# A change to a kernel

A Trainium2 kernel in raw Bass. Each change is traced through the code before it is run; then its result is given, and at the end why.

## The inputs

From the reference program:

~~~python
D_MODEL = 1024
BATCH = 1
SEQ = 512
DEPTH = 2
HEAD_DIM = 64
BLOCK = 128
DIFF_HEADS = 6
DIFF_QK_DIM = HEAD_DIM // 2
DIFF_V_DIM = HEAD_DIM
DIFF_WIDTH = DIFF_HEADS * DIFF_V_DIM
GMLP_GROUPS = 4
GMLP_GROUP_DIM = 64
GMLP_WIDTH = GMLP_GROUPS * GMLP_GROUP_DIM
CHUNK = 128
SWA_HEADS = 6
SWA_KV_HEADS = 2
SWA_GROUP = SWA_HEADS // SWA_KV_HEADS
SWA_WIDTH = SWA_HEADS * HEAD_DIM
WINDOW = 128
MIX_WIDTH = DIFF_WIDTH + GMLP_WIDTH + SWA_WIDTH
IN_SIZES = (DIFF_HEADS * 2 * DIFF_QK_DIM, DIFF_HEADS * 2 * DIFF_QK_DIM, DIFF_WIDTH,
            GMLP_WIDTH, GMLP_WIDTH,
            SWA_WIDTH, SWA_KV_HEADS * HEAD_DIM, SWA_KV_HEADS * HEAD_DIM)
IN_WIDTH = 384 + 384 + 384 + 256 + 256 + 384 + 128 + 128
D_FF = ((-(-8 * D_MODEL // 3) + 255) // 256) * 256
PLE_DIM = 256
N_ATTN_HEADS = DIFF_HEADS + SWA_HEADS
ALIBI_MAX_EXP = 8.0
EPS = 1e-6
NEG_INF = -1e30
RET_HEADS = 4
RET_DK = 128
RET_DV = 128
RET_CHUNK = 128
RET_THETA = 10000.0
DIL_HEADS = 8
DIL_DH = 64
def setup_inputs(seed=0):
    out = dict(first_inputs(seed))
    for name, value in second_inputs(seed + 1).items():
        if name != "x":
            out[name + "_2"] = value
    return out
def setup_inputs(seed=0):
    import zlib
    import numpy as np
    out = dict(_drawn_inputs(seed))
    spreads = {}
    factors = {'lam_q2': 6.723,
     'gmlp_ln_b': 4.587,
     'swa_sinks': 5.18,
     'g_ple_gate': 3.877,
     'ffn_pre_norm_2': 4.539,
     'gla_b_a_2': 5.654,
     'ffn_post_norm_2': 4.741}
    for name, (base, spread) in spreads.items():
        noise = np.random.default_rng([zlib.crc32(name.encode()), seed]).standard_normal(out[name].shape)
        drawn = base * np.exp(spread * noise) if base else spread * noise
        out[name] = __import__('jax').numpy.asarray(drawn.astype(out[name].dtype))
    for name, factor in factors.items():
        out[name] = (out[name] * factor).astype(out[name].dtype)
    return out
~~~

## The kernel

This version passes the check below. Parts that the changes do not touch are left out, as marked.

~~~python
import math
from contextlib import ExitStack
import numpy as np
import concourse.bass as bass
from concourse import mybir
F32 = mybir.dt.float32
F32R = mybir.dt.float32r
I32 = mybir.dt.int32
ACT = mybir.ActivationFunctionType
ALU = mybir.AluOpType
AX = mybir.AxisListType
P = 128
D = 1024
S = 512
KT = D // P
TB = S // P
# ... lines 17 to 22 left out
PLAIN, PAIRS_ST = 10, 17
BLOCK = UNIT // 2
A11, A12, S1, S3, S2, S4, A22 = range(7)
B11, T1, T2, B21, B22, T3, T4 = range(7)
# ... lines 27 to 40 left out
HALF = (slice(0, S // 2), slice(S // 2, S))
# ... lines 42 to 50 left out
def linears():
    out = []
    for l in range(LAYERS):
        out += [(f"a_in{l}", 18, 18, 16 if l else 8), (f"a_out{l}", 8, 0, 9), (f"a_ffn_in{l}", PLAIN, PLAIN + PAIRS_ST, 16),
                (f"a_ffn_out{l}", FT, 0, FT), (f"a_ple_up{l}", 2, 0, 0), (f"a_gate{l}", 8, 11, 8)]
    for l in range(LAYERS):
        n, cat = ((28, 8), (25, 8))[l]
        out += [(f"b_pre_in{l}", PLAIN, PLAIN + PAIRS_ST, 8 if l else 16), (f"b_pre_out{l}", FT, 0, FT),
                (f"b_mix_in{l}", n, n, 8), (f"b_mix_out{l}", 8, 0, cat),
                (f"b_post_in{l}", PLAIN, PLAIN + PAIRS_ST, 8), (f"b_post_out{l}", FT, 0, FT)]
# ... lines 61 to 89 left out
def program(nc, x_in, p_in, weights, cols_in, gmlp_in, dist_in, ident_in, rotary_in,
# ... lines 91 to 93 left out
    with ExitStack() as ctx:
# ... lines 95 to 103 left out
        x = sb("x", [P, KT, S])
        mvh = sb("mvh", [P, KT, S], F32R)
        mvl = sb("mvl", [P, KT, S], F32R)
        big, big_r = sb_shared("big", [P, 28, S], F32R, F32)
        y, y_r = sb_shared("y", [P, KT, S], F32R, F32)
# ... lines 109 to 112 left out
        scr, scr_r = sb_shared("scr", [P, 10, S], F32R, F32)
# ... lines 114 to 116 left out
        rstd_b = sb("rstd_b", [P, S])
        diag = sb("diag", [P, TB, P])
        small = sb("small", [P, 400])
        g1, u1, s1 = scr[:, 0:2, :], scr[:, 2:4, :], scr[:, 4:6, :]
        sq = scr[:, 6:10, :]
        scaled, expo = y[:, 0:4, :], y[:, 4:8, :]
        comb, ptile, onorm = scr[:, 0:2, :], scr[:, 2:4, :], scr[:, 4:6, :]
        def diff_probs(e):
            return big[:, 20 + 4 * e:24 + 4 * e, :]
        def window_probs(e):
            return scr[:, 3:10:3, :] if e else scr[:, 0:3, :]
        def diff_squares(t):
            return scr[:, 6, :] if t < 2 else big[:, 21, :]
# ... lines 130 to 132 left out
        gtmp = scr[:, 7:9, :]
        swapped, dil_out, ret_normal, ret_gated = scr[:, 0:2, :], scr[:, 4:8, :], scr[:, 0:2, :], scr[:, 8:10, :]
# ... lines 135 to 161 left out
        bank_free = sem("bank_free")
# ... lines 163 to 171 left out
        silu_done, hidden_ready = sem("silu_done"), sem("hidden_ready")
# ... lines 173 to 206 left out
        st_sum, st_hi, st_lo = sem("st_sum"), sem("st_hi"), sem("st_lo")
        st_prod, st_copy, st_u = sem("st_prod"), sem("st_copy"), sem("st_u")
# ... lines 209 to 238 left out
        def gla_normal(h):
            return scr[:, (0, 2, 8, 4)[h]:(0, 2, 8, 4)[h] + 2, :].rearrange("p a c -> p (a c)")
# ... lines 241 to 262 left out
        FIRST = [sum(a + b for a, b in WORK[:n]) for n in range(len(WORK) + 1)]
        UNIT_SLOT, UNIT_EARLY = {}, {}
        for s in range(9, 18):
            last = 8 * (s - 8) - 1
            UNIT_SLOT[s] = max(n for n in range(SLOTS) if FIRST[n] <= last and sum(WORK[n]))
# ... lines 268 to 281 left out
        OUT_TILES = ((0, "d0"), (1, "d1"), (3, "g0"), (4, "g1"), (2, "d2"))
        A_ORDER = ["d0", "d1", "w0", "g0", "g1", "w1", "d2", "w2", "w3"]
# ... lines 284 to 306 left out
        PT_ACT = [sum(pt_by_act(q) for q in range(p + 1)) for p in range(PAIRS)]
# ... lines 308 to 328 left out
        B_FIRST = [sum(a + b for a, b in B_WORK[:n]) for n in range(len(B_WORK) + 1)]
# ... lines 330 to 371 left out
        for n in NORM:
            if n in SPLIT_POST:
                parts = [(k, None) for k in range(SPLIT_FROM)] + [(k, h) for h in (0, 1) for k in range(SPLIT_FROM, KT)]
            elif n in SPLIT_PRE or n == "final":
# ... lines 376 to 383 left out
        def part(half):
            return slice(0, S) if half is None else HALF[half]
# ... lines 386 to 392 left out
        def summed_by_pe(name, half):
            if (name, half) == ("final", 1):
                return 3
            return KT - DIRECT.get(name, KT)
# ... lines 397 to 413 left out
        FFN = {n: FT * i for i, n in enumerate(("a_ffn_in0", "a_ffn_in1", "b_pre_in0", "b_post_in0", "b_pre_in1",
# ... lines 415 to 417 left out
        class Pairs:
            def __init__(self, name):
                L, i = lin[name], ffn_no(name)
                self.u0, self.e0, self.i = L.u0, L.e0, i
                self.f0 = FFN[name] + PLAIN // 2
                self.g0 = L.e0 + PLAIN
                self.sum0, self.hi0, self.lo0 = 4 * PAIRS_ST * i, (7 * PAIRS_ST + 4) * i, (7 * PAIRS_ST + 4) * i
                self.prod0, self.copy0, self.u_0 = (7 * PAIRS_ST + 3) * i, 3 * PAIRS_ST * i, PAIRS_ST * i
                self.slot0 = L.u0 + PLAIN
                self.form0 = 7 * i
                self.loads0 = (16 * ((PAIRS_ST + 1) // 2) * i, 16 * (PAIRS_ST // 2) * i)
                m = 4 if name[0] == "a" else 0
                wide = lambda t: t.rearrange("p a (b c) -> p (a b) c", c=S // 2)
                late = [wide(t[:, m + j:m + j + 2, :]) for t in (mvh, mvl) for j in (0, 2)]
                def homes(y, big, scr):
                    ys = [wide(y[:, 2 * j:2 * j + 2, :]) for j in range(1, 4)]
                    tail = [wide(big[:, FT + 2 * j:FT + 2 * j + 2, :]) for j in range(3)]
                    return {B11: ys[0], T3: ys[1], T1: ys[2], B21: tail[0], B22: tail[1], T2: tail[2],
                            T4: wide(scr[:, 6:8, :])}
                self.full, self.low = homes(y, big, scr), homes(y_r, big_r, scr_r)
                tabs = [tab_r[:, 1024 * j:1024 * (j + 1)].rearrange("p (a c) -> p a c", c=S // 2) for j in range(2)]
                pair = lambda t: t.rearrange("p (s a) (b c) -> p s (a b) c", s=2, c=S // 2)
                self.normal = [pair(y[:, 2:6, :]), pair(big[:, FT:FT + 4, :])]
                self.high = {B11: wide(scr_r[:, 8:10, :]), T1: tabs[0], T2: tabs[1]}
                self.high.update(zip((B21, B22, T3, T4), late))
            def block(self, of, form, n=1):
                at = (2 * (self.slot0 % RING) + form) % 8
                return of[:, at // 2:(at + n + 1) // 2, :].rearrange("p a b -> p (a b)")[
                    :, at % 2 * BLOCK:at % 2 * BLOCK + n * BLOCK]
            def hi(self, form, n=1):
                return self.block(w_hi, form, n)
            def lo(self, form, n=1):
                return self.block(w_lo, form, n)
            def sum(self, form, n=1):
                return self.block(w_sum, form, n)
            def raw(self, p, row, half):
                return w_raw[:, (self.slot0 + 2 * (p % 2) + row) % RING, half * BLOCK:(half + 1) * BLOCK]
            def chain_bank(self, p):
                return banks[4 if p % 2 else 6]
            def side_bank(self, p):
                return banks[5 if p % 2 else 7]
        def pair_loop(eng, first, last, body):
            with eng.Fori(0, (last - first) // 2) as t:
                for j in range(2):
                    body(t, first + j)
            if (last - first) % 2:
                body(0, last - 1)
        parted = scr[:, 2:4, :]
        fifth = scr[:, 4, :].rearrange("p (a c) -> p a c", c=S // 2)
        DOWN_BEFORE = {"b_mix_in0": "b_pre_out0", "b_mix_in1": "b_pre_out1", "b_pre_in1": "b_post_out0"}
        def hidden_slot(name):
            return 0 if name[0] == "a" else 4
        Z_AT = {(4, 1): (0, 1), (5, 0): (2, 3)}
        EXP_AT, LN_AT, LOG_AT = (5, 0), (6, 0), (6, 0)
        SUM_AT = {(7 + h, 0): h for h in range(GLA_H)}
        KEY_AT = {(8 + h, 1): h for h in range(GLA_H)}
        GV_AT = {(10 + i, 0): i for i in range(8)}
        KV_AT = {(12 + 2 * h, 1): (h, 0) for h in range(GLA_H)}
        KV_AT.update({(13 + 2 * h, 0): (h, 1) for h in range(GLA_H)})
        O_AT = {(13 + 2 * h, 1): (h, 0) for h in range(GLA_H)}
        O_AT.update({(14 + 2 * h, 0): (h, 1) for h in range(GLA_H)})
        STATS_AT = {(14 + 2 * h, 1): h for h in range(GLA_H)}
        NORM_AT = {(15 + 2 * h, 0): h for h in range(GLA_H)}
        TURN_AT = {(18, 1): 0, (20, 1): 1, (22, 1): 2, (24, 0): 3}
        GATED0 = 2 * LAYERS + RET_H
        block = ctx.enter_context(nc.Block())
        @block.sync
        def _(sp):
            def load(u, slot):
                return sp.dma_start(w_raw[:, slot, :], weights[bass.ds(u, 1), :, :].rearrange("u p n -> p (u n)"))
            sp.dma_start(cols[:, :], cols_in).then_inc(cols_loaded, 16)
            for u in range(RING):
                load(u, u).then_inc(w_loaded[u], 16)
                for k in ((0,), (1,), (2, 3), (4, 5, 6, 7))[u]:
                    sp.dma_start(x[:, k, :], x_in[:, k, :]).then_inc(x_loaded[k], 16)
            sp.dma_start(ident[:, :], ident_in).then_inc(consts, 16)
            def plain(c0, c1, w0, after=None):
                for c in range(c0, min(c0 + RING, c1)) if after else ():
                    p = PAIRS_ST - 1 - (PAIRS_ST - 1 - (c - c0) // 2) % 2
                    if (c - c0) % 2:
                        sp.wait_ge(st_lo, after.lo0 + 7 * (p + 1) + 2)
                    else:
                        sp.wait_ge(st_sum, after.sum0 + 4 * (p + 1))
                    load(w0 + c, c % RING).then_inc(w_loaded[c % RING], 16)
                c0 += RING if after else 0
                turns = (c1 - c0) // RING
                if turns:
                    with sp.Fori(0, turns) as t:
                        for j in range(RING):
                            sp.wait_ge(w_lo_ready, t * RING + c0 - RING + j + 1)
                            load(t * RING + w0 + c0 + j, (c0 + j) % RING).then_inc(w_loaded[(c0 + j) % RING], 16)
                for c in range(c0 + turns * RING, c1):
                    sp.wait_ge(w_lo_ready, c - RING + 1)
                    load(w0 + c, c % RING).then_inc(w_loaded[c % RING], 16)
            def pairs(name):
                L, st = lin[name], Pairs(name)
                def load_row(t, p, row):
                    slot = (st.slot0 + 2 * (p % 2) + row) % RING
                    load(t * 4 + L.w0 + PLAIN + 2 * p + row, slot).then_inc(st_loaded[p % 2][row], 16)
                for p in range(2):
                    sp.wait_ge(w_lo_ready, L.u0 + PLAIN - RING + 2 * p + 2)
                    load_row(0, p, 0)
                    load_row(0, p, 1)
                def body(t, p):
                    if p == 2:
                        sp.wait_ge(st_lo, st.lo0 + 5)
# ... lines 524 to 530 stand in the diff
                pair_loop(sp, 4, PAIRS_ST, body)
            c0, after = RING, None
            for name in [n for n in lin if in_pairs(n)]:
                L = lin[name]
                before = Pairs(after) if after else None
                plain(c0, L.u0 + PLAIN, L.w0 - L.u0, before)
                pairs(name)
                c0, after = L.u0 + PLAIN, name
            plain(c0, UNITS, lin[after].w0 - lin[after].u0 + 2 * FT - PLAIN, Pairs(after))
            for half in range(2):
                for k in range(0, KT, 2):
                    sp.wait_ge(y_ready, KT * half + k + 2)
                    sp.dma_start(y_out[:, k:k + 2, HALF[half]], y[:, k:k + 2, HALF[half]]).then_inc(out_stored, 16)
            sp.wait_ge(out_stored, 16 * KT)
        @block.gpsimd
        def _(pool):
            def split(u, slot, pieces=1):
                pool.wait_ge(w_hi_ready, u + 1)
                for i in range(pieces):
                    at = slice(i * UNIT // pieces, (i + 1) * UNIT // pieces)
                    last = nc.gpsimd.tensor_tensor(w_lo[:, slot, at], w_raw[:, slot, at],
                                                   w_hi[:, slot, at].bitcast(F32), ALU.subtract)
                last.then_inc(w_lo_ready, 1)
            def split_by_dve(n):
                pool.wait_ge(lo_by_dve, n)
                nc.gpsimd.memset(small[:, 312 + n % 8:313 + n % 8], 0.0).then_inc(w_lo_ready, 1)
                done[0] += 1
            def split_in_pieces():
                split(done[0], done[0] % RING, 2)
                done[0] += 1
            done = [0]
            def splits(until):
                u0 = done[0]
# ... lines 564 to 739 left out
        def _(act):
# ... lines 741 to 748 left out
            def square(name, i, src):
                if name in SPLIT_POST:
                    ge(act, sq_used, USED[name] + min(i - 3, RING))
                elif name == "final":
                    if i % KT >= RING:
                        act.wait_ge(sq_used, used(name, i - 3))
                elif name not in SPLIT_PRE:
                    ge(act, sq_used, USED[name] + i - 3)
                elif i % KT >= RING:
# ... lines 758 to 766 left out
            def moving_from_x(name, gain):
                L = lin[name]
                gate = name.startswith("a_gate")
                after_ffn = DOWN_BEFORE.get(name)
# ... lines 771 to 848 left out
                    square(name, k, x[:, k, :])
                for k in range(KT - 1):
                    after_unit(out, 0, k)
                    squared(k)
                act.wait_ge(mixed_free, l + 1)
                for k in range(RING):
                    moved(k)
                after_unit(out, 0, KT - 1)
                for k in range(RING, KT):
                    moved(k)
                squared(KT - 1)
            def ffn_in(name):
                L, st = lin[name], Pairs(name)
                def silu(s):
                    act.wait_ge(bank_free, L.e0 + s + 1)
                    ring = (s // 2) % 2
                    nc.scalar.activation(s1[:, ring, :], g1[:, ring, :], ACT.Silu).then_inc(silu_done, 1)
                def form_high(form):
                    order = (B11, T1, T2, T3, B22, B21, T4)
                    act.wait_ge(form_sum, st.form0 + order.index(form) + 1)
                    nc.scalar.activation(st.high[form], st.full[form], ACT.Copy).then_inc(form_hi, 1)
                def high(form, src, more=1):
                    nc.scalar.activation(st.hi(form), src, ACT.Copy).then_inc(st_hi, more)
                def raw_high(t, p, form, row, half, more=1):
                    act.wait_ge(st_loaded[p % 2][row], t * 16 + st.loads0[p % 2] + 16 * (p // 2 + 1))
                    high(form, st.raw(p, row, half), more)
                def sum_high(t, q, form, more=1):
                    act.wait_ge(st_sum, t * 8 + st.sum0 + 4 * q + (S1, S2, S4, S3).index(form) + 1)
                    high(form, st.sum(form), more)
                def product_done(t, p, n):
                    act.wait_ge(st_prod, t * 14 + st.prod0 + 7 * p + n)
                def fifth_copy(t, p):
                    product_done(t, p, 2)
# ... lines 882 to 890 stand in the diff
                    nc.scalar.activation(mvh[:, hidden_slot(name) + i, :], big[:, i, :], ACT.Copy).then_inc(mv_hi, 1)
# ... lines 892 to 903 stand in the diff
                        form_high(T4)
                    else:
                        sum_high(t, p, S3)
                    if q < PAIRS_ST:
                        raw_high(t, q, A11, 0, 0)
                    if p:
# ... lines 910 to 922 stand in the diff
                        sum_high(t, q, S2)
                        product_done(t, p, 5)
                        raw_high(t, q, A12, 0, 1)
# ... lines 926 to 936 stand in the diff
                        down_cast(1)
                def first_high(form, n, more=1):
                    act.wait_ge(st_sum, st.sum0 + n)
                    high(form, st.sum(form), more)
                for s in range(PLAIN - RING):
                    after_unit(L, 0, s)
                    if s % 2 == 0:
                        silu(s)
                    if s == 4:
                        form_high(B11)
                    if s == 5:
                        form_high(T1)
                        form_high(T2)
                act.wait_ge(unit_done, L.u0 + PLAIN - 3)
                raw_high(0, 0, A11, 0, 0, 2)
                silu(PLAIN - 4)
                act.wait_ge(unit_done, L.u0 + PLAIN - 2)
                first_high(S1, 1)
                first_high(S3, 2)
                silu(PLAIN - 2)
                first_high(S2, 3, 2)
                raw_high(0, 0, A12, 0, 1)
                first_high(S4, 4)
                act.wait_ge(unit_done, L.u0 + PLAIN)
                form_high(B21)
                form_high(B22)
                period(0, 0)
                period(0, 1)
                pair_loop(act, 2, PAIRS_ST - 2, period)
                period(0, PAIRS_ST - 2)
                period(0, PAIRS_ST - 1)
            def down_high(in_name, i):
                c, st = lin[in_name].u0 + PLAIN + i, Pairs(in_name)
                act.wait_ge(st_prod, st.prod0 + 7 * (PAIRS_ST - 1) + (5, 7, 7, 10)[i])
                weight_hi(c % RING, 16 * (c // RING + 1))
            def ffn_out(name, in_name, tail=0):
                L, f0, slot0 = lin[name], FFN[in_name], hidden_slot(name)
                def cast(t, s):
                    act.wait_ge(hidden_ready, t * RING + f0 + s + 1)
# ... lines 976 to 1127 left out
            def silus(L, tiles, unit=None):
                act.wait_ge(bank_free, L.e0 + (tiles[-1] if unit is None else unit) + 1)
                for m in tiles:
                    nc.scalar.activation(big[:, m, :], big[:, m, :], ACT.Silu).then_inc(mixer_gates, 1)
            def beside_gla(at):
                for b in Z_AT.get(at, ()):
                    act.wait_ge(z_done, b + 1)
                    chain(nc.scalar.activation(scr[:, 4 + b, :], banks[4 + b][:, :], ACT.Abs))
                for b in range(TB):
                    if at == EXP_AT:
                        chain(nc.scalar.activation(scr[:, 4 + b, :], scr[:, 4 + b, :], ACT.Exp, scale=-1.0))
                    if at == LN_AT:
                        nc.scalar.activation(scr[:, 4 + b, :], scr[:, 4 + b, :], ACT.Ln, bias=1.0).then_inc(z_soft, 1)
# ... lines 1141 to 1283 left out
        def _(dve):
# ... lines 1285 to 1354 left out
            def enter_halves(name, gain, norm, update, beside):
                L = lin[name]
                low_weights(L.u0 + 1)
                def low(k, half):
                    at = part(half)
                    dve.wait_ge(mv_hi, L.m0 + KT * half + k + 1)
                    nc.vector.scalar_tensor_tensor(out=mvl[:, k, at], in0=x[:, k, at], scalar=col(gain, k),
                                                   in1=mvh[:, k, at].bitcast(F32), op0=ALU.mult,
                                                   op1=ALU.subtract).then_inc(mv_lo, 1)
                for half in range(2):
                    spread_ready(norm, half)
                    for k in range(KT + 1):
# ... lines 1367 to 1370 left out
                        if k:
                            low(k - 1, half)
# ... lines 1373 to 1390 left out
            def enter_mixed(l):
                L, gain, mixed = lin[f"b_post_in{l}"], f"b_post{l}", add_mix(l)
                def low(k):
                    dve.wait_ge(mv_hi, L.m0 + k + 1)
                    nc.vector.scalar_tensor_tensor(out=mvl[:, k, :], in0=x[:, k, :], scalar=col(gain, k),
                                                   in1=mvh[:, k, :].bitcast(F32), op0=ALU.mult,
                                                   op1=ALU.subtract).then_inc(mv_lo, 1)
                for k in range(KT - 1):
                    mixed(k)
                low(0)
                low(1)
                mixed(KT - 1)
                for k in range(2, KT):
                    low(k)
            def ffn_in(name):
                L, f0, st = lin[name], FFN[name], Pairs(name)
                def unit(s):
                    ring = (s // 2) % 2
                    dve.wait_ge(unit_done, L.u0 + s + 1)
                    dst = (g1 if s % 2 == 0 else u1)[:, ring, :]
                    nc.vector.tensor_tensor(dst, banks[LIN[s % 4]][:, :], rstd_b[:, :], ALU.mult).then_inc(bank_free, 1)
                    if s % 2:
                        dve.wait_ge(silu_done, f0 + s // 2 + 1)
                        dve.wait_ge(bank_free, L.e0 + s + 1)
                        nc.vector.tensor_tensor(big[:, s // 2, :], s1[:, ring, :], u1[:, ring, :],
                                                ALU.mult).then_inc(hidden_ready, 1)
                def normal(k):
                    out = st.normal[k // 4][:, :, k % 4, :]
                    last = nc.vector.scalar_tensor_tensor(
                        out=out, in0=x[:, k, :].rearrange("p (a c) -> p a c", c=S // 2),
                        scalar=col(name[:-1].replace("a_ffn_in", "a_pre_ffn").replace("_in", "") + name[-1], k),
                        in1=banks[BCAST][:, :].rearrange("p (a c) -> p a c", c=S // 2), op0=ALU.mult, op1=ALU.mult)
# ... lines 1423 to 1427 left out
                def form_low(form):
                    order = (B11, T1, T2, B21, B22, T3, T4)
                    dve.wait_ge(form_hi, st.form0 + order.index(form) + 1)
                    nc.vector.tensor_tensor(st.low[form], st.full[form], st.high[form].bitcast(F32),
                                            ALU.subtract).then_inc(form_lo, 1)
                def low(form, src, more, n=1):
                    nc.vector.tensor_tensor(st.lo(form, n), src, st.hi(form, n).bitcast(F32),
                                            ALU.subtract).then_inc(st_lo, more)
                def high_ready(t, q, n):
                    dve.wait_ge(st_hi, t * 14 + st.hi0 + 7 * q + n)
                def summed(t, q, form, a, b):
                    nc.vector.tensor_tensor(st.sum(form), a, b, ALU.add).then_inc(st_sum, 1)
                def sum_ready(t, q, n):
                    dve.wait_ge(st_sum, t * 8 + st.sum0 + 4 * q + n)
                def product_done(t, p, n):
                    dve.wait_ge(st_prod, t * 14 + st.prod0 + 7 * p + n)
                def first_sum(t, q):
                    dve.wait_ge(st_loaded[q % 2][1], t * 16 + st.loads0[q % 2] + 16 * (q // 2 + 1))
                    summed(t, q, S1, st.raw(q, 1, 0), st.raw(q, 1, 1))
                def second_sum(t, q):
                    sum_ready(t, q, 1)
                    summed(t, q, S2, st.sum(S1), st.raw(q, 0, 0))
                def fourth_sum(t, q):
                    sum_ready(t, q, 2)
                    summed(t, q, S4, st.sum(S2), st.raw(q, 0, 1))
                def third_sum(t, q):
                    summed(t, q, S3, st.raw(q, 0, 0), st.raw(q, 1, 0))
                def hidden(t, p):
                    product_done(t, p + 1, 3)
                    dve.wait_ge(silu_done, t * 2 + st.f0 + p + 1)
                    dve.wait_ge(st_u, t * 2 + st.u_0 + p + 1)
                    dst = big[:, bass.ds(t * 2 + PLAIN // 2 + p, 1), :].rearrange("p a b -> p (a b)")
                    nc.vector.scalar_tensor_tensor(out=dst, in0=st.chain_bank(p)[:, :], scalar=-1.0,
                                                   in1=g1[:, p % 2, :], op0=ALU.mult,
                                                   op1=ALU.mult).then_inc(hidden_ready, 1)
                def down_low(i):
                    dve.wait_ge(mv_hi, lin[name.replace("in", "out")].m0 + i + 1)
                    at = hidden_slot(name) + i
                    nc.vector.tensor_tensor(mvl[:, at, :], big[:, i, :], mvh[:, at, :].bitcast(F32),
                                            ALU.subtract).then_inc(mv_lo, 1)
                def last_half(t, p):
                    product_done(t, p, 7)
                    chained = st.chain_bank(p)
                    nc.vector.tensor_tensor(chained[:, S // 2:S], chained[:, 0:S // 2], fifth[:, p % 2, :],
                                            ALU.add).then_inc(st_u, 1)
# ... lines 1473 to 1478 stand in the diff
                        product_done(t, p, 2)
                        first_sum(t, q)
                    else:
                        down_low(0)
# ... lines 1483 to 1496 stand in the diff
                            high_ready(t, q, 4)
                            low(A22, st.raw(p, 1, 1), 2)
                        high_ready(t, q, 6)
                        low(A12, st.raw(q, 0, 1), 1)
                    else:
                        low(S3, st.sum(S3), 2)
                        down_low(2)
                        down_low(3)
                    if p == 0:
# ... lines 1506 to 1512 stand in the diff
                    if p:
                        last_half(t, p)
                    if more:
                        third_sum(t, q)
                        high_ready(t, q, 7)
                        low(S2, st.sum(S2, 2), 2, 2)
                def tail():
                    for s in range(4):
                        unit(s)
                    for k in range(KT):
                        normal(k)
                        if k == 1:
                            unit(4)
                    full = st.full
                    dve.wait_ge(dve_chain, chain.n)
                    nc.vector.tensor_tensor(full[T1], full[B11], full[T3], ALU.subtract).then_inc(form_sum, 1)
                    unit(5)
                    dve.wait_ge(form_sum, st.form0 + 2)
                    nc.vector.scalar_tensor_tensor(out=full[T2], in0=full[T1], scalar=-1.0, in1=full[B22], op0=ALU.mult,
                                                   op1=ALU.subtract).then_inc(form_sum, 1)
                    nc.vector.tensor_tensor(full[T3], full[B22], full[T3], ALU.subtract).then_inc(form_sum, 3)
                    dve.wait_ge(form_sum, st.form0 + 3)
                    nc.vector.scalar_tensor_tensor(out=full[T4], in0=full[T2], scalar=-1.0, in1=full[B21], op0=ALU.mult,
                                                   op1=ALU.subtract).then_inc(form_sum, 1)
                    unit(6)
                    form_low(B11)
                    form_low(T1)
                    unit(7)
                    high_ready(0, 0, 2)
                    low(A11, st.raw(0, 0, 0), 2)
                    first_sum(0, 0)
                    third_sum(0, 0)
# ... lines 1545 to 1548 left out
                    summed(0, 0, S4, st.sum(S2), st.raw(0, 0, 1))
                    high_ready(0, 0, 4)
                    low(S1, st.sum(S1, 2), 2, 2)
                    unit(8)
                    high_ready(0, 0, 7)
                    low(A12, st.raw(0, 0, 1), 1)
                    high_ready(0, 0, 8)
                    low(S2, st.sum(S2, 2), 2, 2)
                    unit(9)
                    for form in (B21, B22, T3, T4):
# ... lines 1559 to 1561 left out
                    pair_loop(dve, 2, PAIRS_ST - 2, period)
                    period(0, PAIRS_ST - 2)
                    period(0, PAIRS_ST - 1)
                    hidden(0, PAIRS_ST - 1)
# ... lines 1566 to 1601 left out
            def mixer_slot(n):
# ... lines 1603 to 1619 left out
                else:
                    h, jt = r // TB, r % TB
                    w = S - jt * P
# ... lines 1623 to 1627 left out
                    nc.vector.tensor_tensor(y[:, 4 * (h % 2) + jt, 0:w], banks[4 + r % 2][:, 0:w],
                                            tab[:, h * S:h * S + w], ALU.mult).then_inc(ret_decayed, 1)
# ... lines 1630 to 1688 left out
            def attention_slot(l, n):
# ... lines 1690 to 1752 left out
                elif n < len(GROUPS):
# ... lines 1754 to 1856 left out
            def beside_gla(at):
                if at == LOG_AT:
                    for b in range(TB):
                        dve.wait_ge(z_soft, b + 1)
                        nc.vector.scalar_tensor_tensor(out=scr[:, b, :], in0=banks[4 + b][:, :], scalar=0.0,
                                                       in1=scr[:, 4 + b, :], op0=ALU.min,
                                                       op1=ALU.subtract).then_inc(log_a, 1)
                if at in SUM_AT:
# ... lines 1865 to 1867 left out
                    nc.vector.tensor_copy(dec, banks[1][:, GLA_CHUNK - 1:S:GLA_CHUNK])
# ... lines 1869 to 1876 left out
                if at in KEY_AT:
                    h = KEY_AT[at]
                    dve.wait_ge(gsc_done, h + 1)
                    nc.vector.tensor_tensor(scr[:, 4 + h, :].rearrange("p (b c) -> p b c", c=P),
# ... lines 1881 to 2077 left out
        def _(pe):
# ... lines 2079 to 2145 left out
            def halves(norm, product):
                for half in range(2):
                    for i in range(SPLIT_FROM, KT):
                        for k in range(KT):
                            last = product(i, k, half)
# ... lines 2151 to 2248 left out
                        if i == 3:
                            last.then_inc(mv_free, 1)
                    last.then_inc(unit_done, 1)
                    paired_units(name)
                    return
                if beside is None and units is None:
                    rest(L, body, RING)
                    return
                for s in range(RING, units or L.n):
                    if s >= done:
                        body(0, s)
                    if beside is not None:
                        beside(s)
            def paired_units(name):
                L, st = lin[name], Pairs(name)
                def product(t, p, bank, weight, n_hi, n_lo, form, begin, more=1):
                    if p == 0:
                        order = (B11, T1, T2, B21, B22, T3, T4)
                        pe.wait_ge(form_hi, st.form0 + order.index(form) + 1)
                        pe.wait_ge(form_lo, st.form0 + order.index(form) + 1)
                    pe.wait_ge(st_hi, t * 14 + st.hi0 + 7 * p + n_hi)
                    high, low = st.high[form], st.low[form]
                    for k in range(4):
                        w = st.hi(weight)[:, k * P:(k + 1) * P]
                        nc.tensor.matmul(bank, w, high[:, k, :], start=(begin and k == 0), stop=False,
                                         skip_group_check=True)
                        nc.tensor.matmul(bank, w, low[:, k, :], start=False, stop=False, skip_group_check=True)
                    pe.wait_ge(st_lo, t * 14 + st.lo0 + 7 * p + n_lo)
                    for k in range(4):
                        w = st.lo(weight)[:, k * P:(k + 1) * P]
                        last = nc.tensor.matmul(bank, w, high[:, k, :], start=False, stop=(k == 3),
                                                skip_group_check=True)
# ... lines 2281 to 2287 stand in the diff
                def period(t, p):
                    chained, left, right = (st.chain_bank(p)[:, 0:S // 2], st.side_bank(p)[:, 0:S // 2],
                                            st.side_bank(p)[:, S // 2:S])
                    if p == 1:
                        pe.wait_ge(bank_free, st.g0)
# ... lines 2293 to 2300 stand in the diff
                    product(t, p, chained, S2, 5 if p else 6, 7, T2, False)
                    copied(t, p, 2)
# ... lines 2303 to 2309 stand in the diff
                down_first(name.replace("in", "out"), lambda: fourth(0, PAIRS_ST - 1, 3))
            def down_first(name, fourth_last):
                L, st, at = lin[name], Pairs(name.replace("out", "in")), hidden_slot(name)
                slot = L.u0 % RING
                def high(n):
                    w = w_hi[:, slot, n * P:(n + 1) * P]
                    nc.tensor.matmul(banks[BACK[n]][:, :], w, mvh[:, at, :], start=True, stop=False)
                    nc.tensor.matmul(banks[BACK[n]][:, :], w, mvl[:, at, :], start=False, stop=False)
                def low(n):
                    return nc.tensor.matmul(banks[BACK[n]][:, :], w_lo[:, slot, n * P:(n + 1) * P], mvh[:, at, :],
                                            start=False, stop=False)
                pe.wait_ge(w_hi_ready, L.u0 + 1)
                pe.wait_ge(mv_lo, L.m0 + 1)
                high(0)
                high(1)
                pe.wait_ge(w_lo_ready, L.u0 + 1)
                low(0)
                low(1)
                for n in (2, 5):
                    high(n)
                    low(n)
                fourth_last()
                pe.wait_ge(hidden_ready, st.f0 + PAIRS_ST - 1)
                high(3)
                low(3)
                pe.wait_ge(bank_free, L.e0 - 1)
                high(4)
                low(4)
                pe.wait_ge(bank_free, L.e0)
                high(7)
                low(7)
                pe.wait_ge(hidden_ready, st.f0 + PAIRS_ST)
                high(6)
                low(6).then_inc(unit_done, 1)
# ... lines 2344 to 2455 left out
            def mixer_slot(n):
# ... lines 2457 to 2502 left out
                def ret_scores_of():
# ... lines 2504 to 2508 left out
                    nc.tensor.matmul(banks[4 + r % 2][:, 0:S - jt * P], big[:, RK + h, jt * P:(jt + 1) * P],
                                     big[:, RQ + h, jt * P:S], start=True, stop=True).then_inc(ret_scores, 1)
# ... lines 2511 to 2544 left out
                for i, k in B_OUT.get(n, ()):
# ... lines 2546 to 2596 left out
            def attention_slot(l, n):
# ... lines 2598 to 2632 left out
                def products(half):
                    n0 = FIRST[n] + (WORK[n][0] if half else 0)
                    for i in range(n0, n0 + WORK[n][half]):
# ... lines 2636 to 2645 left out
                        elif s == 17:
# ... lines 2647 to 2756 left out
            def attention_tail(l):
# ... lines 2758 to 2765 left out
                def product(i, k, half):
                    if k == 0 and half == 0:
                        pe.wait_ge(w_lo_ready, out.u0 + i + 1)
                    n = i + 3 * half
                    if k == 0 and half:
                        pe.wait_ge(y_scaled, 11 * l + BACK_A.index(BACK_A[n]) + 1)
                    return three(banks[BACK_A[n]], (out.u0 + i) % RING, k, k, k == 0, k == KT - 1, half)
                halves(f"a_out{l}", product)
            def gate_units(l):
                L = lin[f"a_gate{l}"]
                def product(i, k, half):
                    if k == 0 and half == 0:
                        pe.wait_ge(w_lo_ready, L.u0 + i + 1)
                    n = i + 3 * half
                    if k == 0:
                        pe.wait_ge(bank_free, L.e0 + n - 3)
                    return three(banks[LIN[n % 4]], (L.u0 + i) % RING, k, k, k == 0, k == KT - 1, half)
                halves(f"a_ple{l}", product)
# ... lines 2784 to 2802 left out
            def beside_gla(at):
# ... lines 2804 to 2808 left out
                for b in Z_AT.get(at, ()):
                    nc.tensor.matmul(banks[4 + b][:, :], big[0:33, GA, b * P:(b + 1) * P],
                                     tab[0:33, 256:768], start=True, stop=True).then_inc(z_done, 1)
                if at in SUM_AT:
# ... lines 2813 to 2815 left out
                    for b in range(TB):
                        last = nc.tensor.matmul(banks[0][:, b * P:(b + 1) * P],
                                                scr[:, b, h * P:(h + 1) * P], tab[:, 0:128], start=True, stop=True)
# ... lines 2819 to 2855 left out
            def gla_values(h, i):
# ... lines 2857 to 2862 left out
                for b in (2 * i, 2 * i + 1):
                    c0 = b % 2 * GLA_DV
                    last = nc.tensor.matmul(banks[i][:, c0:c0 + GLA_DV], scr[:, 4 + h, b * P:(b + 1) * P],
# ... lines 2866 to 3005 left out
def constants():
# ... lines 3007 to 3010 left out
    rel = np.arange(S)[None] - p
# ... lines 3012 to 3017 left out
    pos = np.arange(S, dtype=np.float32)
# ... lines 3019 to 3021 left out
    a_dil, s_dil = np.zeros((P, S), np.float32), np.zeros((P, 1), np.float32)
# ... lines 3023 to 3035 left out
def kernel(**inputs):
# ... lines 3037 to 3042 left out
    arrays = {
        "x": np.ascontiguousarray(i["x"][0].T.reshape(KT, P, S).transpose(1, 0, 2)),
        "p": np.ascontiguousarray(i["p"][:, 0].transpose(0, 2, 1).reshape(LAYERS, 2, P, S).transpose(0, 2, 1, 3)),
# ... lines 3046 to 3052 left out
    out = nc.dram_tensor("out_y", (P, KT, S), F32, kind="ExternalOutput").ap()
# ... lines 3054 to 3056 left out
    return np.ascontiguousarray(y.transpose(1, 0, 2).reshape(D, S).T)[None]
~~~

## The check

Each version is built for the chip and then run in the instruction-level simulator with its race detector on. The run must end, and the outputs must be finite and agree with the reference within bounds. A version can fail by a data race, a semaphore race, a deadlock, NaN or inf, wrong values, a read of memory that it has not written, or a refusal by the build. The simulator fills memory that was never written with NaN and refuses most reads of bytes that still belong to an earlier tile.

## Change 1, to the kernel above

~~~diff
--- before.py
+++ after.py
@@ -524,7 +524,7 @@
                     else:
                         sp.wait_ge(st_sum, t * 8 + st.sum0 + 4 * (p - 1))
                     load_row(t, p, 0)
-                    sp.wait_ge(st_lo, t * 14 + st.lo0 + 7 * (p - 1) + (4 if p == 2 else 2))
+                    sp.wait_ge(st_lo, t * 14 + st.lo0 + 7 * (p - 1) + {2: 4, 3: 3}.get(p, 2))
                     load_row(t, p, 1)
                 body(0, 2)
                 body(0, 3)
@@ -882,9 +882,13 @@
                     if p >= 2:
                         act.wait_ge(st_u, t * 2 + st.u_0 + p - 1)
                     nc.scalar.activation(fifth[:, p % 2, :], st.side_bank(p)[:, S // 2:S], ACT.Copy).then_inc(st_copy, 1)
+                def silu_pair(t, p):
+                    act.wait_ge(bank_free, t * 2 + st.g0 + p + 1)
+                    g = g1[:, p % 2, :]
+                    nc.scalar.activation(g, g, ACT.Silu).then_inc(silu_done, 1)
                 def sixth_copy(t, p):
                     product_done(t, p, 4)
-                    nc.scalar.activation(parted[:, p % 2, S // 2:S], st.chain_bank(p)[:, 0:S // 2],
+                    nc.scalar.activation(parted[:, (p + 1) % 2, S // 2:S], st.chain_bank(p)[:, 0:S // 2],
                                          ACT.Copy).then_inc(st_copy, 1)
                 def down_cast(i):
                     act.wait_ge(hidden_ready, FFN[name] + i + 1)
@@ -892,12 +896,17 @@
                 def period(t, p):
                     q = p + 1
                     product_done(t, p, 1)
-                    if p < 2:
+                    if p == 0:
+                        act.wait_ge(hidden_ready, st.f0 - 1)
+                    elif p == 1:
                         act.wait_ge(hidden_ready, st.f0)
                     else:
                         ge(act, bank_free, t * 2 + st.g0 + p - 1)
-                    nc.scalar.activation(parted[:, p % 2, 0:S // 2], st.chain_bank(p)[:, 0:S // 2],
+                    nc.scalar.activation(parted[:, (p + 1) % 2, 0:S // 2], st.chain_bank(p)[:, 0:S // 2],
                                          ACT.Copy).then_inc(st_copy, 1)
+                    if p == 1:
+                        silu_pair(t, 0)
+                        sum_high(t, 1, S4)
                     if p == 0:
                         form_high(T3)
                         fifth_copy(t, p)
@@ -910,13 +919,17 @@
                         fifth_copy(t, p)
                     if p == 0:
                         sixth_copy(t, p)
+                    if p == 1:
+                        product_done(t, p, 3)
+                        raw_high(t, p, A22, 1, 1)
                     if q < PAIRS_ST:
                         sum_high(t, q, S1)
                     else:
                         down_cast(2)
-                    if p:
+                    if p > 1:
                         product_done(t, p, 3)
-                    raw_high(t, p, A22, 1, 1, 1 if q < PAIRS_ST else 3)
+                    if p != 1:
+                        raw_high(t, p, A22, 1, 1, 1 if q < PAIRS_ST else 3)
                     if p:
                         sixth_copy(t, p)
                     if q < PAIRS_ST:
@@ -926,11 +939,10 @@
                     else:
                         down_cast(3)
                         down_high(name, 0)
-                    act.wait_ge(bank_free, t * 2 + st.g0 + p + 1)
-                    g = g1[:, p % 2, :]
-                    nc.scalar.activation(g, g, ACT.Silu).then_inc(silu_done, 1)
-                    if q < PAIRS_ST:
-                        sum_high(t, q, S4)
+                    if p:
+                        silu_pair(t, p)
+                        if q < PAIRS_ST:
+                            sum_high(t, q, S4)
                     if q == PAIRS_ST - 1:
                         act.wait_ge(mv_free, st.i + 1)
                         down_cast(0)
@@ -1473,6 +1485,9 @@
                 def period(t, p):
                     q = p + 1
                     more = q < PAIRS_ST
+                    if p == 1:
+                        high_ready(t, q, 1)
+                        low(S3, st.sum(S3), 1)
                     if more:
                         high_ready(t, q, 2)
                         low(A11, st.raw(q, 0, 0), 1)
@@ -1483,14 +1498,17 @@
                         down_low(1)
                     if p:
                         hidden(t, p - 1)
-                        high_ready(t, q, 4)
+                        high_ready(t, q, 3 if p == 1 else 4)
                         low(A22, st.raw(p, 1, 1), 1 if more else 2)
                     if more:
                         product_done(t, p, 4)
                         second_sum(t, q)
                         sum_ready(t, q, 2)
-                        if p:
+                        if p > 1:
                             low(S1, st.sum(S1, 2), 2, 2)
+                        elif p:
+                            high_ready(t, q, 4)
+                            low(S1, st.sum(S1), 1)
                         else:
                             high_ready(t, q, 3)
                             low(S1, st.sum(S1), 1)
@@ -1506,7 +1524,7 @@
                         last_half(t, p)
                     product_done(t, p, 6)
                     dve.wait_ge(st_copy, t * 6 + st.copy0 + 3 * p + 3)
-                    nc.vector.tensor_tensor(g1[:, p % 2, :], st.side_bank(p)[:, :], parted[:, p % 2, :],
+                    nc.vector.tensor_tensor(g1[:, p % 2, :], st.side_bank(p)[:, :], parted[:, (p + 1) % 2, :],
                                             ALU.add).then_inc(bank_free, 1)
                     if more:
                         fourth_sum(t, q)
@@ -2281,7 +2299,7 @@
                     last.then_inc(st_prod, more)
                 def fourth(t, p, more=1):
                     pe.wait_ge(st_u, t * 2 + st.u_0 + p + 1)
-                    product(t, p + 1 if p else 0, st.chain_bank(p)[:, 0:S // 2], A22, 4 if p else 11, 2 if p else 11, T4,
+                    product(t, p + 1 if p else 0, st.chain_bank(p)[:, 0:S // 2], A22, 4 if p else 11, (2 if p == PAIRS_ST - 1 else 3) if p else 11, T4,
                             False, more)
                 def copied(t, p, n):
                     pe.wait_ge(st_copy, t * 6 + st.copy0 + 3 * p + n)
@@ -2293,8 +2311,8 @@
                     elif p:
                         pe.wait_ge(hidden_ready, t * 2 + st.f0 + p - 1)
                         pe.wait_ge(bank_free, t * 2 + st.g0 + p - 1)
-                    product(t, p, chained, A11, 2, 1, B11, True)
-                    product(t, p, right, S1, 3, 2 if p == 1 else 4, T1, True, 1 if p else 2)
+                    product(t, p, chained, A11, 2, 1 if p < 2 else 2, B11, True)
+                    product(t, p, right, S1, 3 if p < 2 else 4, 2 if p == 1 else 4, T1, True, 1 if p else 2)
                     if p:
                         fourth(t, p - 1)
                     copied(t, p, 1)
@@ -2303,7 +2321,7 @@
                     product(t, p, left, A12, 6 if p else 7, 5, B21, False)
                     product(t, p, right, S4, 7 if p else 8, 7, B22, False)
                     copied(t, p, 3)
-                    product(t, p, chained, S3, 8 if p else 4, 11 if p else 4, T3, False)
+                    product(t, p, chained, S3, 8 if p else 4, (4, 8)[p] if p < 2 else 11, T3, False)
                 for p in range(2):
                     period(0, p)
                 pair_loop(pe, 2, PAIRS_ST, period)
~~~

### Trace

1. Hunks in order.
- SP row-1 reload: the `st_lo` count at p=3 goes from 2 to 3.
- Act: `silu_pair` is new. `sixth_copy` writes `parted[(p + 1) % 2]`.
- Act period head: the p=0 wait drops from `hidden_ready >= st.f0` to `st.f0 - 1`. The chain copy goes to `parted[(p + 1) % 2]`. At p=1, silu 0 and the S4(1) high move here.
- Act A22: at p=1 it precedes S1. The silu and S4 tail is skipped at p=0.
- DVE: at p=1 an early S3 low is added, A22 waits for count 3, and S1 is lowered alone.
- DVE add reads `parted[(p + 1) % 2]`.
- PE: new `n_hi`/`n_lo` constants for A11, S1, A22 and S3.

2. `st_hi`, relative to `hi0`. The prologue gives A11 2, S1 3, S3 4, S2 6, A12 7, S4 8.
- Act p=0: A11(1) 9, S1 10, A22(0) 11, S2 12, A12 13.
- Act p=1: S4(1) 14, S3(1) 15, A11(2) 16, A22(1) 17, S1(2) 18, S2 19, A12 20, S4 21.
- p=2 starts with S3(2) at 22.

From base 14, A22(1) is 3 and S1(2) is 4. PE's `3 if p < 2 else 4` for S1(2) and 4 for `fourth(1)` both cover them. For p >= 3, S1 sits at 3 and A22 at 4, so waiting for 4 is merely stricter. The last period adds S3 (120) and A22 with 3 (123), which is 7*17+4. The counts agree.

3. `st_lo`, relative to `lo0`. The prologue gives A11 2, S1 pair 4, A12 5, S2 pair 7. Through q=1 the base becomes 14. The p=1 lows are S3(1) 15, A11(2) 16, A22(1) 17, S1(2) 18, A12 19, S2 pair 21.
- PE p=1 S3 waits for 7+8=15, which matches.
- PE p=2 A11 waits for 14+2=16, which matches.
- `fourth(1)` waits for 14+3=17, which matches.
- SP at p=3 waits for 14+3=17, the A22(1) low, so row 1 is reloaded only after that read.
- A middle trip, p=5: A11 1, A22 2, S1 pair 4. PE waits for 2 and 3, which is stricter only.

4. Could moving S4(1) into Act p=1 make a cycle? DVE p=0 ends with `high_ready(t, q, 7)`, i.e. 14. Act reaches that after `product_done(1, 1)`, `hidden_ready >= f0` and `bank_free >= g0 + 1`. PE's A11(1) needs `st_hi` 9 and `st_lo` 8, both made earlier in the p=0 periods. The DVE add for p=0 precedes the S2 low in DVE order. No cycle appears in the printed lines.

5. `parted` is `scr[:, 2:4, :]`, the same bytes as `u1`. Plain units use `ring = (s // 2) % 2`, so s=7 uses `u1[1]` and s=9 uses `u1[0]`.
- Act p=0 now writes slot 1. Its last reader is the hidden multiply of s=7, the fourth of five, which makes `hidden_ready` `f0 - 1`. That is exactly the new wait.
- p=1 writes slot 0 after `f0`.
- p=2 rewrites slot 1 after `bank_free >= g0 + 1`, the add of p=0.

For `parted`, the weaker wait fits the swapped slots.

6. The removed `f0` wait at p=0 may have covered other bytes. In the same Act period, p=0 next runs `form_high(T3)` and `fifth_copy(t, p)`. The latter writes `fifth[:, 0, :]`. The declaration is `fifth = scr[:, 4, :].rearrange("p (a c) -> p a c", c=S // 2)`, so the target is `scr[:, 4, 0:256]`. Also `s1 = scr[:, 4:6, :]`, hence `s1[:, 0, :]` is `scr[:, 4, :]`. Unit s=9 has ring 0, and DVE executes `nc.vector.tensor_tensor(big[:, s // 2, :], s1[:, ring, :], u1[:, ring, :], ...)`. It reads all 512 columns of `scr[:, 4, :]` and raises `hidden_ready` to `f0`. Act at p=0 no longer waits for that value. The slot swap moved `parted`, but `fifth` did not move.

7. Does another wait order the fifth copy after that read? The copy's own wait is `product_done(t, p, 2)`; the `p >= 2` wait does not apply. At p=0, `st_prod` passes 2 when product S1 increments by 2, to 3. What PE needs for that:
- `st_hi` 3.
- `form_hi` and `form_lo` for B11 and T1.
- `st_lo` 4.

PE at p=0 takes neither the `p == 1` nor the `elif p` wait.

DVE order in `tail` is `form_low(B11)`, `form_low(T1)`, `unit(7)`, low A11 (2), sums, `low(S1, st.sum(S1, 2), 2, 2)` (4), `unit(8)`, low A12, low S2 pair, `unit(9)`. Every value PE waits on is produced before `unit(8)`, so PE's completion says nothing about `unit(9)`.

8. The other Act waits before the copy are checked in turn.
- `silu(PLAIN - 2)` waits for `bank_free` of unit 8 only.
- `first_high` for S1 to S4 waits for sums made before `unit(8)`.
- `raw_high` waits for loads.
- `unit_done >= u0 + PLAIN` is PE's matmul, not DVE's multiply.
- `form_high(B21)`, `B22` and `T3` wait for `form_sum`, which is finished before `unit(6)`.

DVE waits for Act's `silu_done` in `unit(9)`, but that silu precedes the copy and gives only the opposite direction. The two engines are therefore unordered: an Act write and a DVE read of `scr[:, 4, 0:256]`. As the Trainium skill's architecture overview says, engines run in parallel and synchronise only through semaphores.

9. Other places. `sixth_copy` at p=0 writes `parted[1]`, already released. `g1[0]` is written by the p=0 add, behind `unit(9)` on DVE and after silu 8 through `silu_done`. `silu_pair(0)` waits for that add, and `hidden(0)` waits for `silu_done` `f0 + 1`. The A22 high at p=1 keeps its `product_done(t, p, 3)`. No second fault found.

10. Weighing: counts and slot swaps are consistent, and no deadlock shows. The dropped `f0` wait leaves Act's fifth copy at p=0 unordered against the hidden multiply of plain unit 9 on `scr[:, 4, :]`. The missing edge exists on every schedule, so the race detector is expected to report it at the first FFN. Wrong values would come only if the copy actually overtook the read, so the race ranks first.

Verdict before the run: it fails with a data race (chance of passing: 7 in 100).

### Result

The version failed with a data race.

~~~text
RaceCondition: Single-core race (core 0)
WRITE(scr) without proper synchronization with prior op READ(scr) which is DVE instruction #456, but this WRITE is only synchronized with DVE instructions through #452.
Prior Instruction I-7833 : DVE TensorTensor wait:S[bank_free]>=32 out=[dt.float32@big_set+2048:[[14336, 128], [1, 512]]] in=[dt.float32@scr_set+2048:[[5120, 128], [1, 512]], dt.float32@scr_set+1024:[[5120, 128], [1, 512]]] op=AluOpType.mult  update:S[hidden_ready]++1
Current Instruction I-2841 : ACT Activation wait:S[st_prod]>=2 out=[dt.float32@scr_set+2048:[[5120, 128], [1, 256]]] in=[dt.float32@bank7_set+256:[[512, 128], [1, 256]], 0, 1, 0] func=ActivationFunctionType.Copy  update:S[st_copy]++1
~~~

## Trying a fix

Steps 6 to 8 found this: ACT #I-2841 is `fifth_copy(0, 0)`, released by `st_prod` 2, and DVE #I-7833 is unit 9's hidden multiply reading `scr[:, 4, :]`. The repair must order that copy after `hidden_ready` reaches `st.f0`, leaving the early chain copy alone.

~~~diff
--- before.py
+++ after.py
@@ -910,4 +910,5 @@
                     if p == 0:
                         form_high(T3)
+                        act.wait_ge(hidden_ready, st.f0)
                         fifth_copy(t, p)
                         form_high(T4)
~~~

The wait covers the increment of unit 9's multiply, so both it and the later ACT writes follow the read. It cannot close a cycle: `unit(9)` needs only ACT work issued before `period(0, 0)`. The chain copy keeps its weaker wait, and `parted[1]` was last read by unit 7. No count changes. The remaining risk is a second fault in the reordered `st_hi` and `st_lo` sequence, which recounts consistently at p=0, 1 and 2. Chance of passing: 88 in 100.

The patched version passed the check.

The run confirms that ordering the copy after `hidden_ready` reaches `st.f0` removes the race, in the simulator and not on a chip. The patch cures the fault. "The repair must order that copy" is too strong: bytes that unit 9 does not read would also do. It gives up overlap of the fifth copy and later ACT work at p=0 with unit 9, and leaves the `st.f0` wait at p=1 redundant. The chain copy stays early.

## Why change 1 failed

In the kernel before the change, Act's `act.wait_ge(hidden_ready, st.f0)` at the head of p=0 stood before three later copies into `scr`: the chain copy, the fifth copy and the sixth copy. The chain and sixth copies had their slot swapped, so the weaker count is enough for them. The fifth copy kept its bytes and still needed the old count.

The rule is that engines are ordered only by semaphores, and the Trainium skill's architecture overview calls unsynced access to the same memory a real hazard. A chip could therefore corrupt unit 9's hidden tile if the copy came first (not run).

The trace in hindsight. The forecast before the run of the change was right. Steps 6 to 8 decided it and hold.

Step 7 passes over left-out lines between `third_sum(0, 0)` and the S4 sum. The patched version keeps the moved S4, the swapped slots and the changed counts and passes, which settles the doubts in steps 2 to 5 and 9 in the simulator only. Step 9 found no second fault, and none showed once the first was gone.

To carry over. When a wait on a shared scratch region is weakened because one buffer's slots were swapped, list every later access by that engine that the old wait also covered. For each, check that the new count, or another wait before it, still orders it after the last conflicting access to its bytes.
